# A change to a kernel

A Trainium2 kernel in Tile. Each change is traced through the code before it is run; then its result is given, and at the end why.

## The inputs

From the reference program:

~~~python
D_MODEL = 1024
BATCH = 1
SEQ = 512
DEPTH = 1
MIX_WIDTH = D_MODEL
ATTN_WIDTH = MIX_WIDTH // 2
LRU_WIDTH = MIX_WIDTH - ATTN_WIDTH
DIFF_HEAD_DIM = 64
DIFF_V_DIM = 2 * DIFF_HEAD_DIM
N_DIFF_HEADS = ATTN_WIDTH // DIFF_V_DIM
ROPE_DIM = DIFF_HEAD_DIM // 4
ROPE_THETA = 500000.0
Q_BLOCK = 128
LRU_BLOCKS = 8
LRU_BLOCK_WIDTH = LRU_WIDTH // LRU_BLOCKS
CONV_WIDTH = 4
CONV_PAD = (2, 1)
LRU_C = 8.0
N_DIRS = 2
N_KEYS = 128
N_EXPERTS = N_KEYS * N_KEYS
PEER_HEADS = 8
PEER_TOPK = 16
DIM_KEY = 128
HALF_KEY = DIM_KEY // 2
PEER_BLOCK = 128
PLE_DIM = 256
POS_OFFSET_MAX = 1024
EPS = 1e-6
Q_COLS = N_DIFF_HEADS * 2 * DIFF_HEAD_DIM
K_COLS = N_DIFF_HEADS * 2 * DIFF_HEAD_DIM
V_COLS = N_DIFF_HEADS * DIFF_V_DIM
IN_COLS = Q_COLS + K_COLS + V_COLS + 2 * LRU_WIDTH
kernel_name = "hybrid_diffattn_rglru_peer_encoder"
~~~

The reference program's inputs, by name, type and shape:

~~~text
x: float32 [1, 512, 1024]
p: float32 [1, 1, 512, 256]
positions: int32 [1, 512]
norm_mix_g: float32 [1, 1024]
w_in: float32 [1, 1024, 2560]
lambda_q1: float32 [1, 64]
lambda_k1: float32 [1, 64]
lambda_q2: float32 [1, 64]
lambda_k2: float32 [1, 64]
diff_norm_g: float32 [1, 128]
conv_w: float32 [1, 4, 512]
conv_b: float32 [1, 512]
lru_wa: float32 [1, 2, 8, 64, 64]
lru_ba: float32 [1, 2, 512]
lru_wx: float32 [1, 2, 8, 64, 64]
lru_bx: float32 [1, 2, 512]
lru_lambda: float32 [1, 2, 512]
lru_norm_g: float32 [1, 512]
w_out: float32 [1, 1024, 1024]
norm_ffn_g: float32 [1, 1024]
peer_wq: float32 [1, 1024, 1024]
peer_keys1: float32 [1, 128, 64]
peer_keys2: float32 [1, 128, 64]
peer_u: float32 [1, 16384, 1024]
peer_v: float32 [1, 16384, 1024]
norm_ple_g: float32 [1, 1024]
ple_w_gate: float32 [1, 1024, 1024]
ple_w_proj: float32 [1, 256, 1024]
final_norm_g: float32 [1024]
~~~

## The kernel

This version passes the check below.

~~~python
import math
from contextlib import ExitStack
import numpy as np
import concourse.bass as bass
import concourse.tile as tile
from concourse import mybir
from concourse.masks import make_identity
from concourse._compat import with_exitstack
F32 = mybir.dt.float32
R = mybir.dt.float32r
BF = mybir.dt.bfloat16
I32 = mybir.dt.int32
U32 = mybir.dt.uint32
AF = mybir.ActivationFunctionType
ALU = mybir.AluOpType
AX = mybir.AxisListType
PSUM = bass.MemoryType.PSUM
P = 128
D = 1024
DK = D // P
T = 512
NT = T // P
EPS = 1e-6
HEADS = 8
K = 16
ROPE_THETA = 500000.0
LAMBDA_INIT = 0.8 - 0.6 * math.exp(-0.3 * 0)
NEG = -3.0e38
ND_U, ND_V = 3, 3
TB = 16
GBUFS = 4
BG_U, BG_V, SIDE = 3.4, 1.8, 0.3
C_MIX, C_FFN, C_PLE, C_CW, C_CB, C_BA, C_BX, C_LAM, C_LNG, C_DNG = 0, 8, 16, 24, 40, 44, 52, 60, 68, 72
N_VEC = 73
ROW_LEN = [K // (a + 1) for a in range(K)]
ROW_START = [sum(ROW_LEN[:a]) for a in range(K)]
NCAND = sum(ROW_LEN)
@with_exitstack
def trunk(ctx, tc, x, xT, pT, pos, w_lru, w_qkv, w_out, w_q, keys, wab, w_gate, w_proj,
          vec, row, ut, u, v, out, dbg=None):
    nc = tc.nc
    const = ctx.enter_context(tc.tile_pool(name="const", bufs=1))
    ident = const.tile([P, P], F32, name="ident")
    make_identity(nc, ident)
    ones = const.tile([P, P], F32, name="ones")
    nc.gpsimd.memset(ones, 1.0)
    vc = const.tile([P, N_VEC], F32, name="vc")
    nc.sync.dma_start(vc, vec)
    dng = const.tile([P, 1], F32, name="dng")
    nc.vector.tensor_scalar(dng, vc[:, C_DNG:C_DNG + 1], 1.0 - LAMBDA_INIT, None, op0=ALU.mult)
    h = const.tile([P, NT, D], F32, name="h")
    rstd = const.tile([P, 4, NT], F32, name="rstd")
    def col(c):
        return vc[:, c:c + 1]
    def split(src, hi, lo, scale=None):
        nc.scalar.activation(hi, src, AF.Copy, scale=1.0 if scale is None else scale)
        if scale is None:
            nc.vector.tensor_sub(lo, src, hi.bitcast(F32))
        else:
            nc.vector.scalar_tensor_tensor(lo, src, scale, hi.bitcast(F32), op0=ALU.mult, op1=ALU.subtract)
    def mm3(ps, lh, ll, rh, rl, first, last):
        nc.tensor.matmul(ps, lhsT=lh, rhs=rh, start=first, stop=False)
        nc.tensor.matmul(ps, lhsT=lh, rhs=rl, start=False, stop=False)
        nc.tensor.matmul(ps, lhsT=ll, rhs=rh, start=False, stop=last)
    def rsqrt_mean(dst, ss, n):
        nc.vector.tensor_scalar(dst, ss, 1.0 / n, EPS, op0=ALU.mult, op1=ALU.add)
        nc.scalar.activation(dst, dst, AF.Sqrt)
        nc.vector.reciprocal(dst, dst)
    def bcast_rows(pool, ps, cols):
        for i, c in enumerate(cols):
            dg = pool.tile([P, P], F32, tag="diag", name="dg", bufs=2)
            nc.vector.tensor_scalar(dg, ident, c, None, op0=ALU.mult)
            nc.tensor.matmul(ps[:, i * P:(i + 1) * P], lhsT=ones, rhs=dg, start=True, stop=True)
    with ExitStack() as st:
        res = st.enter_context(tc.tile_pool(name="res", bufs=1))
        wk = st.enter_context(tc.tile_pool(name="wk", bufs=2))
        mm = st.enter_context(tc.tile_pool(name="mm", bufs=4, space=PSUM))
        tr = st.enter_context(tc.tile_pool(name="tr", bufs=2, space=PSUM))
        rc = st.enter_context(tc.tile_pool(name="rc", bufs=2, space=PSUM))
        qk = res.tile([P, NT, D], F32, name="qk")
        vh = res.tile([P, NT, T], R, name="vh")
        vl = res.tile([P, NT, T], R, name="vl")
        sq8 = res.tile([P, 64], F32, name="sq8")
        s1 = ExitStack()
        ga = s1.enter_context(tc.tile_pool(name="ga", bufs=1))
        uc = ga.tile([P, 4, T], F32, name="uc")
        gz = ga.tile([P, 4, T], F32, name="gz")
        gates = ga.tile([P, 16, T], F32, name="gates")
        av = ga.tile([P, 8, T], F32, name="av")
        sx = ExitStack()
        ra = sx.enter_context(tc.tile_pool(name="ra", bufs=1, side="right"))
        wr = sx.enter_context(tc.tile_pool(name="wr", bufs=2, side="right"))
        xgh = ra.tile([P, DK, T], R, name="xgh")
        xgl = ra.tile([P, DK, T], R, name="xgl")
        def lru_w(ct):
            w = wr.tile([P, DK, P], F32, tag="w", name="w", bufs=3)
            nc.sync.dma_start(w, w_lru[ct])
            wh = wr.tile([P, DK, P], R, tag="wh", name="wh")
            wl = wr.tile([P, DK, P], R, tag="wl", name="wl")
            split(w, wh, wl)
            return wh, wl
        xrs = []
        for k2 in range(4):
            xr = wr.tile([P, 2, T], F32, tag="w", name="xr", bufs=3)
            nc.sync.dma_start(xr, xT[2 * k2 * P:2 * (k2 + 1) * P, :].rearrange("(k p) t -> p k t", p=P))
            for kk in range(2):
                k = 2 * k2 + kk
                split(xr[:, kk, :], xgh[:, k, :], xgl[:, k, :], scale=col(C_MIX + k))
            if k2 == 0:
                wnext = lru_w(0)
        for t in range(NT):
            nc.scalar.dma_start(h[:, t, :], x[t * P:(t + 1) * P, :])
            nc.scalar.activation(gates[:, 12:14, :].rearrange("p a b -> p (a b)"), h[:, t, :], AF.Square,
                                 accum_out=rstd[:, 3, t:t + 1])
        rsqrt_mean(rstd[:, 0, :], rstd[:, 3, :], D)
        rb = ra.tile([P, T], F32, name="rb")
        sp = res.tile([P, 8], F32, name="sp")
        spz = res.tile([P, 8], F32, name="spz")
        spw = res.tile([P, 8], F32, name="spw")
        ncl = res.tile([P, 2, 8], F32, name="ncl")
        lam = res.tile([P, 4], F32, name="lam")
        sin = res.tile([P, NT, 8], F32, name="sin")
        cos = res.tile([P, NT, 8], F32, name="cos")
        def rates():
            lam8 = vc[:, C_LAM:C_LAM + 8]
            nc.vector.scalar_tensor_tensor(sp, lam8, -1.0, lam8, op0=ALU.mult, op1=ALU.min)
            nc.scalar.activation(spz, sp, AF.Exp)
            nc.vector.tensor_scalar(spw, spz, 2.0, None, op0=ALU.add)
            nc.vector.reciprocal(spw, spw)
            nc.vector.tensor_mul(spz, spz, spw)
            nc.vector.tensor_mul(spw, spz, spz)
            nc.vector.memset(sp, 1.0 / 21.0)
            for n in range(19, -1, -2):
                nc.vector.tensor_mul(sp, sp, spw)
                nc.vector.tensor_scalar(sp, sp, 1.0 / n, None, op0=ALU.add)
            nc.vector.tensor_mul(sp, sp, spz)
            nc.vector.tensor_scalar(spz, lam8, -1.0, 0.0, op0=ALU.mult, op1=ALU.max)
            nc.vector.scalar_tensor_tensor(sp, sp, 2.0, spz, op0=ALU.mult, op1=ALU.add)
            nc.vector.tensor_scalar(ncl[:, 0, :], sp, -8.0, None, op0=ALU.mult)
            nc.vector.tensor_scalar(ncl[:, 1, :], sp, 8.0, None, op0=ALU.mult)
            lamv = wk.tile([P, 4, 64], F32, name="lamv", bufs=1)
            nc.sync.dma_start(lamv, row[:, 0:256].to_broadcast([P, 256]).rearrange("p (a b) -> p a b", a=4))
            for m in range(2):
                nc.vector.tensor_mul(lamv[:, 2 * m, :], lamv[:, 2 * m, :], lamv[:, 2 * m + 1, :])
                nc.vector.reduce_sum(lam[:, m:m + 1], lamv[:, 2 * m, :], axis=AX.X)
            nc.scalar.activation(lam[:, 0:2], lam[:, 0:2], AF.Exp)
            nc.vector.tensor_sub(lam[:, 2:3], lam[:, 1:2], lam[:, 0:1])
            nc.vector.tensor_scalar(lam[:, 2:3], lam[:, 2:3], LAMBDA_INIT, None, op0=ALU.subtract)
        def rotary():
            posi = wk.tile([P, NT], I32, name="posi", bufs=1)
            nc.sync.dma_start(posi, pos)
            posf = wk.tile([P, NT], F32, name="posf", bufs=1)
            nc.vector.tensor_copy(posf, posi)
            invf = wk.tile([P, 8], F32, name="invf", bufs=1)
            for i in range(8):
                nc.gpsimd.memset(invf[:, i:i + 1], float(np.float32(ROPE_THETA ** (-2.0 * i / 16.0))))
            ang = wk.tile([P, NT, 8], F32, name="ang", bufs=1)
            nc.vector.tensor_tensor(ang, posf[:, :, None].to_broadcast([P, NT, 8]),
                                    invf[:, None, :].to_broadcast([P, NT, 8]), op=ALU.mult)
            rnd = wk.tile([P, NT, 8], F32, name="rnd", bufs=1)
            magic = 12582912.0
            nc.vector.tensor_scalar(rnd, ang, 1.0 / (2.0 * math.pi), magic, op0=ALU.mult, op1=ALU.add)
            nc.vector.tensor_scalar(rnd, rnd, magic, None, op0=ALU.subtract)
            tp = 2.0 * math.pi
            c1 = math.floor(tp * 2 ** 8) / 2 ** 8
            c2 = math.floor((tp - c1) * 2 ** 20) / 2 ** 20
            c3 = tp - c1 - c2
            for c in (c1, c2, c3):
                nc.vector.scalar_tensor_tensor(ang, rnd, -c, ang, op0=ALU.mult, op1=ALU.add)
            lim = 3.1415925
            nc.vector.tensor_scalar(ang, ang, lim, -lim, op0=ALU.min, op1=ALU.max)
            nc.scalar.activation(sin, ang, AF.Sin)
            nc.vector.scalar_tensor_tensor(ang, ang, -1.0, ang, op0=ALU.mult, op1=ALU.min)
            nc.vector.tensor_scalar(ang, ang, math.pi / 2, None, op0=ALU.add)
            nc.scalar.activation(cos, ang, AF.Sin)
        for ct in range(8):
            wh, wl = wnext
            if ct < 7:
                wnext = lru_w(ct + 1)
            ps = mm.tile([P, T], F32, tag="mm", name="ps")
            for k in range(DK):
                mm3(ps, wh[:, k, :], wl[:, k, :], xgh[:, k, :], xgl[:, k, :], k == 0, k == DK - 1)
            if ct == 0:
                psr = tr.tile([P, T], F32, tag="tr", name="psr")
                bcast_rows(wk, psr, [rstd[:, 0, t:t + 1] for t in range(NT)])
                nc.scalar.copy(rb, psr)
            if ct < 4:
                wa = wr.tile([P, 4, P], F32, tag="wa", name="wa")
                nc.sync.dma_start(wa, wab[ct])
                wah = wr.tile([P, 4, P], R, tag="wah", name="wah")
                wal = wr.tile([P, 4, P], R, tag="wal", name="wal")
                split(wa, wah, wal)
                up = wr.tile([P, T + 4], F32, tag="up", name="up", bufs=1)
                nc.gpsimd.memset(up, 0.0)
                nc.vector.tensor_mul(up[:, 2:T + 2], ps, rb)
                nc.scalar.activation(uc[:, ct, :], up[:, 0:T], AF.Identity,
                                     scale=col(C_CW + ct), bias=col(C_CB + ct))
                for k in range(1, 4):
                    nc.vector.scalar_tensor_tensor(uc[:, ct, :], up[:, k:k + T], col(C_CW + 4 * k + ct),
                                                   uc[:, ct, :], op0=ALU.mult, op1=ALU.add)
                uh = wr.tile([P, T], R, tag="uh", name="uh", bufs=1)
                ul = wr.tile([P, T], R, tag="ul", name="ul", bufs=1)
                split(uc[:, ct, :], uh, ul)
                for da in range(4):
                    i = da * 4 + ct
                    psg = rc.tile([P, T], F32, tag="rc", name="psg")
                    mm3(psg, wah[:, da, :], wal[:, da, :], uh, ul, True, True)
                    bias = (C_BA, C_BX)[da % 2] + (da // 2) * 4 + ct
                    nc.scalar.activation(gates[:, i, :], psg, AF.Sigmoid, bias=col(bias))
            else:
                nc.vector.tensor_mul(gz[:, ct - 4, :], ps, rb)
                if ct == 5:
                    rates()
                if ct == 6:
                    rotary()
        late_mix = []
        def recurrence():
            for ct in range(4):
                nc.scalar.activation(gz[:, ct, :], gz[:, ct, :], AF.Gelu_apprx_tanh)
            yield
            for dc in range(8):
                i = (dc // 4) * 8 + dc % 4
                nc.scalar.activation(av[:, dc, :], gates[:, i, :], AF.Exp, scale=ncl[:, 0, dc:dc + 1])
                nc.scalar.activation(gates[:, i, :], gates[:, i, :], AF.Tanh, scale=ncl[:, 1, dc:dc + 1])
                tmp = wk.tile([P, T], F32, tag="tmp", name="tmp")
                nc.vector.tensor_mul(tmp, av[:, dc, :], av[:, dc, :])
                nc.vector.scalar_tensor_tensor(gates[:, i, :], tmp, 1.0, gates[:, i, :], op0=ALU.add, op1=ALU.mult)
                nc.vector.tensor_mul(gates[:, i + 4, :], gates[:, i + 4, :], uc[:, dc % 4, :])
                yield
            for dc in range(8):
                i = (dc // 4) * 8 + dc % 4
                nc.scalar.activation(gates[:, i, :], gates[:, i, :], AF.Sqrt)
                nc.vector.tensor_mul(gates[:, i, :], gates[:, i, :], gates[:, i + 4, :])
                a_, b_, o_ = av[:, dc, :], gates[:, i, :], gates[:, i + 4, :]
                if dc >= 4:
                    a_, b_, o_ = a_[:, ::-1], b_[:, ::-1], o_[:, ::-1]
                nc.vector.tensor_tensor_scan(o_, a_, b_, 0.0, op0=ALU.mult, op1=ALU.add)
                yield
            for ct in range(4):
                nc.vector.tensor_add(gates[:, ct, :], gates[:, 4 + ct, :], gates[:, 12 + ct, :])
                nc.vector.tensor_mul(gates[:, ct, :], gates[:, ct, :], gz[:, ct, :])
                nc.scalar.activation(gz[:, ct, :], gates[:, ct, :], AF.Square)
                yield
        rg = recurrence()
        for blk in range(3):
            accs = []
            for t in range(NT):
                pst = mm.tile([P, T], F32, tag="mm", name="pst")
                accs.append(pst)
            for k2 in range(4):
                w2 = wr.tile([P, 2, T], F32, tag="w", name="w2", bufs=3)
                nc.sync.dma_start(w2, w_qkv[blk, :, 2 * k2:2 * k2 + 2, :])
                wh2 = wr.tile([P, 2, T], R, tag="wh", name="wh2")
                wl2 = wr.tile([P, 2, T], R, tag="wl", name="wl2")
                split(w2, wh2, wl2)
                for kk in range(2):
                    k = 2 * k2 + kk
                    for t in range(NT):
                        mm3(accs[t], xgh[:, k, t * P:(t + 1) * P], xgl[:, k, t * P:(t + 1) * P],
                            wh2[:, kk, :], wl2[:, kk, :], k == 0, k == DK - 1)
                for _ in range(2):
                    next(rg, None)
            for t in range(NT):
                rs = rstd[:, 0, t:t + 1]
                if blk < 2:
                    nc.scalar.activation(qk[:, t, blk * T:(blk + 1) * T], accs[t], AF.Copy, scale=rs)
                else:
                    split(accs[t], vh[:, t, :], vl[:, t, :], scale=rs)
                if blk == 1:
                    g = qk[:, t, :].rearrange("p (g d) -> p g d", d=64)
                    x1, x2 = g[:, :, 0:8], g[:, :, 8:16]
                    cb = cos[:, t, None, :].to_broadcast([P, 16, 8])
                    sb = sin[:, t, None, :].to_broadcast([P, 16, 8])
                    rt = wk.tile([P, 4, 16, 8], F32, tag="tmp", name="rt")
                    nc.vector.tensor_mul(rt[:, 0], x1, cb)
                    nc.vector.tensor_mul(rt[:, 1], x2, sb)
                    nc.vector.tensor_mul(rt[:, 2], x2, cb)
                    nc.vector.tensor_mul(rt[:, 3], x1, sb)
                    nc.vector.tensor_sub(x1, rt[:, 0], rt[:, 1])
                    nc.vector.tensor_add(x2, rt[:, 2], rt[:, 3])
        for _ in rg:
            pass
        sx.close()
        mx = st.enter_context(tc.tile_pool(name="mx", bufs=1, side="right", reuse_waits="tile"))
        mixh = mx.tile([P, DK, T], R, name="mixh")
        mixl = mx.tile([P, DK, T], R, name="mixl")
        for ct in range(4):
            split(gates[:, ct, :], mixh[:, 4 + ct, :], mixl[:, 4 + ct, :], scale=col(C_LNG + ct))
        psq = tr.tile([P, T], F32, tag="tr", name="psq")
        for t in range(NT):
            for ct in range(4):
                nc.tensor.matmul(psq[:, 2 * t:2 * t + 2], lhsT=gz[:, ct, t * P:(t + 1) * P], rhs=ones[:, 0:2],
                                 start=ct == 0, stop=ct == 3)
        nc.vector.tensor_copy(sq8[:, 0:8], psq[:, 0:8])
        rsqrt_mean(rstd[:, 1, :], sq8[:, 0:8].rearrange("p (t two) -> p t two", two=2)[:, :, 0], 512)
        s1.close()
        at = st.enter_context(tc.tile_pool(name="at", bufs=1, reuse_waits="tile"))
        aw = st.enter_context(tc.tile_pool(name="aw", bufs=2, reuse_waits="tile"))
        wo = st.enter_context(tc.tile_pool(name="wo", bufs=1, side="right", reuse_waits="tile"))
        def wo_load(half):
            woh = wo.tile([P, 4, D], R, tag="woh", name="woh")
            wol = wo.tile([P, 4, D], R, tag="wol", name="wol")
            for k in range(4):
                w = wo.tile([P, D], F32, tag="w", name="w", bufs=2)
                nc.sync.dma_start(w, w_out[(half * 4 + k) * P:(half * 4 + k + 1) * P, :])
                split(w, woh[:, k, :], wol[:, k, :])
                yield
            yield woh, wol
        def rec_out():
            for x_ in wo_load(1):
                yield
            woh, wol = x_
            for t in range(NT):
                tt = slice(t * P, (t + 1) * P)
                for n in range(2):
                    ns = slice(n * T, (n + 1) * T)
                    psb = rc.tile([P, T], F32, tag="rc", name="psb")
                    for k in range(4):
                        mm3(psb, mixh[:, 4 + k, tt], mixl[:, 4 + k, tt], woh[:, k, ns], wol[:, k, ns], k == 0, k == 3)
                    nc.vector.scalar_tensor_tensor(h[:, t, ns], psb, rstd[:, 1, t:t + 1], h[:, t, ns],
                                                   op0=ALU.mult, op1=ALU.add)
                    yield
        ro = rec_out()
        oT = at.tile([P, 4, T], F32, name="oT")
        rd = at.tile([P, 16], F32, name="rd")
        osq = at.tile([P, 4, T], F32, name="osq")
        for hd in range(4):
            qkh = aw.tile([P, 2, T], R, tag="qkh", name="qkh")
            qkl = aw.tile([P, 2, T], R, tag="qkl", name="qkl")
            for s in range(2):
                pt = tr.tile([P, T], F32, tag="tr", name="pt")
                g = s * 4 + hd
                for t in range(NT):
                    nc.tensor.transpose(pt[:, t * P:(t + 1) * P], qk[:, t, g * P:(g + 1) * P], ident)
                split(pt, qkh[:, s, :], qkl[:, s, :])
            wTh = aw.tile([P, NT, T], R, tag="wTh", name="wTh", bufs=1)
            wTl = aw.tile([P, NT, T], R, tag="wTl", name="wTl", bufs=1)
            for qt in range(NT):
                sm = aw.tile([P, 8], F32, tag="sm", name="sm", bufs=4)
                pe = aw.tile([P, 2, T], F32, tag="pe", name="pe", bufs=3)
                for m in range(2):
                    r0, r1 = m * 64, m * 64 + 64
                    pss = mm.tile([P, T], F32, tag="mm", name="pss")
                    qs = slice(qt * P, (qt + 1) * P)
                    mm3(pss, qkh[r0:r1, 0, qs], qkl[r0:r1, 0, qs], qkh[r0:r1, 1, :], qkl[r0:r1, 1, :], True, True)
                    nc.vector.reduce_max(sm[:, m:m + 1], pss, axis=AX.X)
                    nc.vector.tensor_scalar(sm[:, 2 + m:3 + m], sm[:, m:m + 1], -0.125, None, op0=ALU.mult)
                    nc.scalar.activation(pe[:, m, :], pss, AF.Exp, scale=0.125, bias=sm[:, 2 + m:3 + m],
                                         accum_out=sm[:, 4 + m:5 + m])
                nc.vector.reciprocal(sm[:, 6:8], sm[:, 4:6])
                nc.vector.tensor_mul(sm[:, 7:8], sm[:, 7:8], lam[:, 2:3])
                nc.scalar.activation(pe[:, 1, :], pe[:, 1, :], AF.Copy, scale=sm[:, 7:8])
                nc.vector.scalar_tensor_tensor(pe[:, 0, :], pe[:, 0, :], sm[:, 6:7], pe[:, 1, :],
                                               op0=ALU.mult, op1=ALU.add)
                pw = tr.tile([P, NT, P], F32, tag="tr", name="pw")
                for kt in range(NT):
                    nc.tensor.transpose(pw[:, kt, :], pe[:, 0, kt * P:(kt + 1) * P], ident)
                split(pw, wTh[:, :, qt * P:(qt + 1) * P], wTl[:, :, qt * P:(qt + 1) * P])
                next(ro, None)
            pso = mm.tile([P, T], F32, tag="mm", name="pso")
            hs = slice(hd * P, (hd + 1) * P)
            for kt in range(NT):
                mm3(pso, vh[:, kt, hs], vl[:, kt, hs], wTh[:, kt, :], wTl[:, kt, :], kt == 0, kt == NT - 1)
            nc.scalar.activation(oT[:, hd, :], pso, AF.Copy, scale=1.0)
            nc.scalar.activation(osq[:, hd, :], pso, AF.Square)
        for _ in ro:
            pass
        for x_ in wo_load(0):
            pass
        woh, wol = x_
        pq = tr.tile([P, T], F32, tag="tr", name="pq")
        for i in range(16):
            nc.tensor.matmul(pq[:, 2 * i:2 * i + 2], lhsT=osq[:, i // 4, (i % 4) * P:(i % 4 + 1) * P],
                             rhs=ones[:, 0:2], start=True, stop=True)
        nc.vector.tensor_copy(sq8[:, 0:32], pq[:, 0:32])
        rsqrt_mean(rd, sq8[:, 0:32].rearrange("p (t two) -> p t two", two=2)[:, :, 0], P)
        for hd in range(4):
            pb = tr.tile([P, T], F32, tag="tr", name="pb")
            bcast_rows(wk, pb, [rd[:, 4 * hd + t:4 * hd + t + 1] for t in range(NT)])
            nc.scalar.activation(oT[:, hd, :], oT[:, hd, :], AF.Copy, scale=dng)
            nc.vector.tensor_mul(oT[:, hd, :], oT[:, hd, :], pb)
            split(oT[:, hd, :], mixh[:, hd, :], mixl[:, hd, :])
        for t in range(NT):
            tt = slice(t * P, (t + 1) * P)
            for n in range(2):
                ns = slice(n * T, (n + 1) * T)
                psa = mm.tile([P, T], F32, tag="mm", name="psa")
                for k in range(4):
                    mm3(psa, mixh[:, k, tt], mixl[:, k, tt], woh[:, k, ns], wol[:, k, ns], k == 0, k == 3)
                nc.vector.tensor_add(h[:, t, ns], h[:, t, ns], psa)
    if dbg is not None and "h1" in dbg:
        for t in range(NT):
            nc.sync.dma_start(dbg["h1"][t * P:(t + 1) * P, :], h[:, t, :])
        if "stop" in dbg:
            return
    peer = ctx.enter_context(tc.tile_pool(name="peer", bufs=1))
    dram = ctx.enter_context(tc.tile_pool(name="dram", bufs=1, space=bass.MemoryType.DRAM))
    NU, NV = ND_U * P, ND_V * P
    NTB = NV // TB
    gd = dram.tile([NTB, P, P * TB], F32, name="gd")
    ld = dram.tile([P, P, NU], F32, name="ld")
    x2g = peer.tile([P, NT - ND_U, D], F32, name="x2g")
    qidx = peer.tile([P, NT - ND_U, P], I32, name="qidx")
    qidxv = peer.tile([P, NT - ND_V, P], I32, name="qidxv")
    qg = peer.tile([P, NT, P], F32, name="qg")
    gx = ctx.enter_context(ExitStack())
    gp = gx.enter_context(tc.tile_pool(name="gp", bufs=GBUFS))
    pss = ctx.enter_context(ExitStack())
    psu = pss.enter_context(tc.tile_pool(name="psu", bufs=2, space=PSUM))
    ux = ExitStack()
    xp = ux.enter_context(tc.tile_pool(name="xp", bufs=1))
    x2h = xp.tile([P, DK, T], R, name="x2h")
    x2l = xp.tile([P, DK, T], R, name="x2l")
    up = ux.enter_context(tc.tile_pool(name="up", bufs=2, reuse_waits="tile"))
    def u_load(j):
        ur = up.tile([P, DK, P], F32, tag="ur", name="ur", bufs=3)
        nc.sync.dma_start(ur, ut[j])
        return ur
    def u_split(ur):
        uh = up.tile([P, DK, P], R, tag="uh", name="uh")
        ul = up.tile([P, DK, P], R, tag="ul", name="ul")
        split(ur, uh, ul)
        return uh, ul
    def u_mm(uhl):
        uh, ul = uhl
        psl = psu.tile([P, NU], F32, tag="psl", name="psl")
        for k in range(DK):
            mm3(psl, uh[:, k, :], ul[:, k, :], x2h[:, k, 0:NU], x2l[:, k, 0:NU], k == 0, k == DK - 1)
        lg = up.tile([P, NU], F32, tag="lg", name="lg", bufs=3)
        nc.scalar.activation(lg, psl, AF.Gelu_apprx_tanh)
        return lg
    e0 = ExitStack()
    bp = e0.enter_context(tc.tile_pool(name="bp", bufs=1, side="right"))
    iota = bp.tile([P, P], F32, name="iota")
    nc.gpsimd.iota(iota, pattern=[[1, P]], base=0, channel_multiplier=0, allow_small_or_imprecise_dtypes=True)
    iob = bp.tile([P, K], BF, name="iob")
    nc.vector.tensor_copy(iob, iota[:, 0:K])
    starts = bp.tile([P, K], BF, name="starts")
    dstart = bp.tile([P, K], BF, name="dstart")
    for a in range(K):
        nc.gpsimd.memset(starts[:, a:a + 1], float(ROW_START[a]))
        nc.gpsimd.memset(dstart[:, a:a + 1], float(ROW_START[a] - (ROW_START[a - 1] if a else 0)))
    qh = bp.tile([P, HEADS, T], R, name="qh")
    ql = bp.tile([P, HEADS, T], R, name="ql")
    kh = bp.tile([P, 2 * P], R, name="kh")
    kl = bp.tile([P, 2 * P], R, name="kl")
    psb = e0.enter_context(tc.tile_pool(name="psb", bufs=2, space=PSUM))
    with ExitStack() as st:
        nw = st.enter_context(tc.tile_pool(name="nw", bufs=2, side="right"))
        frow = nw.tile([P, D], F32, name="frow", bufs=1)
        nc.sync.dma_start(frow, row[:, 256:256 + D].to_broadcast([P, D]))
        x2 = nw.tile([P, NT, D], F32, name="x2", bufs=1)
        for t in range(NT):
            jk = nw.tile([P, D], F32, tag="junk", name="jk", bufs=1)
            nc.scalar.activation(jk, h[:, t, :], AF.Square, accum_out=rstd[:, 3, t:t + 1])
            rsqrt_mean(rstd[:, 2, t:t + 1], rstd[:, 3, t:t + 1], D)
            nc.scalar.activation(x2[:, t, :], h[:, t, :], AF.Copy, scale=rstd[:, 2, t:t + 1])
        for k in range(DK):
            pt = psb.tile([P, T], F32, tag="tr", name="pt")
            for t in range(NT):
                nc.tensor.transpose(pt[:, t * P:(t + 1) * P], x2[:, t, k * P:(k + 1) * P], ident)
            split(pt, x2h[:, k, :], x2l[:, k, :], scale=col(C_FFN + k))
        for hd in range(HEADS):
            w = nw.tile([P, DK, P], F32, tag="w", name="w", bufs=3)
            nc.sync.dma_start(w, w_q[hd])
            wh = nw.tile([P, DK, P], R, tag="wh", name="wh")
            wl = nw.tile([P, DK, P], R, tag="wl", name="wl")
            split(w, wh, wl)
            ps = psb.tile([P, T], F32, tag="mm", name="ps", bufs=2)
            for k in range(DK):
                mm3(ps, wh[:, k, :], wl[:, k, :], x2h[:, k, :], x2l[:, k, :], k == 0, k == DK - 1)
            split(ps, qh[:, hd, :], ql[:, hd, :])
        kr = nw.tile([P, 2 * P], F32, name="kr", bufs=1)
        nc.sync.dma_start(kr, keys)
        split(kr, kh, kl)
        for t in range(ND_U, NT):
            nc.vector.tensor_mul(x2g[:, t - ND_U, :], x2[:, t, :], frow)
    bw = e0.enter_context(tc.tile_pool(name="bw", bufs=2, side="right", reuse_waits="tile"))
    def topk(t, res):
        tt = slice(t * P, (t + 1) * P)
        v12 = bw.tile([P, 2, HEADS, K], F32, tag="v12", name="v12", bufs=1)
        i12 = bw.tile([P, 2, HEADS, K], U32, tag="i12", name="i12", bufs=1)
        for hd in range(HEADS):
            pk = psb.tile([P, 2, P], F32, tag="tr", name="pk")
            mm3(pk, qh[:, hd, tt], ql[:, hd, tt], kh, kl, True, True)
            sc = bw.tile([P, 2, P], F32, tag="sc", name="sc")
            nc.scalar.copy(sc, pk)
            for f in range(2):
                s8 = sc[:, f, :]
                va, vb = v12[:, f, hd, 0:8], v12[:, f, hd, 8:16]
                nc.vector.max(va, s8)
                nc.vector.max_index(i12[:, f, hd, 0:8], va, s8)
                nc.vector.match_replace(s8, va, s8, NEG)
                nc.vector.max(vb, s8)
                nc.vector.max_index(i12[:, f, hd, 8:16], vb, s8)
                yield 1.0
        cand = bw.tile([P, HEADS, NCAND], F32, tag="cand", name="cand", bufs=1)
        a = 0
        while a < K:
            b = a + 1
            while b < K and ROW_LEN[b] == ROW_LEN[a]:
                b += 1
            n, ln = b - a, ROW_LEN[a]
            dst = cand[:, :, ROW_START[a]:ROW_START[a] + n * ln]
            if n > 1:
                dst = dst.rearrange("p h (n l) -> p h n l", l=ln)
                nc.vector.tensor_tensor(dst, v12[:, 0, :, a:b, None].to_broadcast([P, HEADS, n, ln]),
                                        v12[:, 1, :, None, 0:ln].to_broadcast([P, HEADS, n, ln]), op=ALU.add)
            else:
                nc.vector.tensor_tensor(dst, v12[:, 0, :, a:b].to_broadcast([P, HEADS, ln]),
                                        v12[:, 1, :, 0:ln], op=ALU.add)
            a = b
        yield 1.0
        tv = bw.tile([P, HEADS, K], F32, tag="tv", name="tv", bufs=1)
        tp_ = bw.tile([P, HEADS, K], U32, tag="tp", name="tp_", bufs=1)
        for hd in range(HEADS):
            c = cand[:, hd, :]
            va, vb = tv[:, hd, 0:8], tv[:, hd, 8:16]
            nc.vector.max(va, c)
            nc.vector.max_index(tp_[:, hd, 0:8], va, c)
            nc.vector.match_replace(c, va, c, NEG)
            nc.vector.max(vb, c)
            nc.vector.max_index(tp_[:, hd, 8:16], vb, c)
            if hd % 2:
                yield 1.2
        g = qg[:, t, :].rearrange("p (h k) -> p h k", h=HEADS)
        nc.vector.tensor_tensor(g, tv, tv[:, :, 0:1].to_broadcast([P, HEADS, K]), op=ALU.subtract)
        nc.scalar.activation(g, g, AF.Exp)
        gs = bw.tile([P, HEADS, 2], F32, tag="gs", name="gs")
        nc.vector.reduce_sum(gs[:, :, 0:1], g, axis=AX.X)
        nc.vector.reciprocal(gs[:, :, 1:2], gs[:, :, 0:1])
        nc.vector.tensor_tensor(g, g, gs[:, :, 1:2].to_broadcast([P, HEADS, K]), op=ALU.mult)
        yield 0.8
        S4 = [P, HEADS, K, K]
        H3 = [P, HEADS, K]
        tpb = bw.tile(H3, BF, tag="tpb", name="tpb", bufs=1)
        nc.vector.tensor_copy(tpb, tp_)
        i1f = bw.tile(H3, BF, tag="i1f", name="i1f", bufs=1)
        nc.vector.tensor_copy(i1f, i12[:, 0])
        i2b = bw.tile(H3, BF, tag="i2b", name="i2b", bufs=1)
        nc.vector.tensor_copy(i2b, i12[:, 1])
        d1 = bw.tile(H3, BF, tag="d1", name="d1", bufs=1)
        nc.vector.tensor_copy(d1[:, :, 0:1], i1f[:, :, 0:1])
        nc.vector.tensor_sub(d1[:, :, 1:K], i1f[:, :, 1:K], i1f[:, :, 0:K - 1])
        ge = bw.tile(S4, BF, tag="ge", name="ge", bufs=1)
        pr = bw.tile(S4, BF, tag="pr", name="pr", bufs=1)
        p8 = bw.tile([P, HEADS, K, 8], BF, tag="p8", name="p8", bufs=1)
        e1 = bw.tile(H3, F32, tag="e1", name="e1")
        e2 = bw.tile(H3, F32, tag="e2", name="e2")
        bq = bw.tile(H3, F32, tag="bq", name="bq", bufs=1)
        bqb = bw.tile(H3, BF, tag="bqb", name="bqb", bufs=1)
        def total(dst, src):
            nc.vector.tensor_add(p8, src[:, :, :, 0:8], src[:, :, :, 8:16])
            nc.vector.reduce_sum(dst, p8, axis=AX.X)
        nc.vector.tensor_tensor(ge, tpb[:, :, :, None].to_broadcast(S4),
                                starts[:, None, None, :].to_broadcast(S4), op=ALU.is_ge)
        yield 2.5
        nc.vector.tensor_tensor(pr, ge, d1[:, :, None, :].to_broadcast(S4), op=ALU.mult)
        total(e1, pr)
        yield 3
        nc.vector.tensor_tensor(pr, ge, dstart[:, None, None, :].to_broadcast(S4), op=ALU.mult)
        total(bq, pr)
        nc.vector.tensor_sub(bqb, tpb, bq)
        yield 3
        nc.vector.tensor_tensor(ge, bqb[:, :, :, None].to_broadcast(S4),
                                iob[:, None, None, :].to_broadcast(S4), op=ALU.is_equal)
        yield 2.2
        nc.vector.tensor_tensor(pr, ge, i2b[:, :, None, :].to_broadcast(S4), op=ALU.mult)
        total(e2, pr)
        yield 3
        f1, f2 = e1.rearrange("p h k -> p (h k)"), e2.rearrange("p h k -> p (h k)")
        if t >= ND_U:
            nc.vector.scalar_tensor_tensor(bq, e1, 128.0, e2, op0=ALU.mult, op1=ALU.add)
            nc.vector.tensor_copy(qidx[:, t - ND_U, :], bq.rearrange("p h k -> p (h k)"))
        if t >= ND_V:
            nc.vector.scalar_tensor_tensor(bq, e2, 128.0, e1, op0=ALU.mult, op1=ALU.add)
            nc.vector.tensor_copy(qidxv[:, t - ND_V, :], bq.rearrange("p h k -> p (h k)"))
        res.append((f1, f2))
        yield 0.8
    def build(t, f1, f2):
        trs = []
        for i, src in enumerate((f1, f2, qg[:, t, :])):
            pt = psb.tile([P, P], F32, tag="tr", name="ptt")
            nc.tensor.transpose(pt, src, ident)
            sT = bw.tile([P, P], F32, tag=f"sT{i}", name="sT", bufs=1)
            nc.scalar.copy(sT, pt)
            trs.append(sT)
        S3 = [P, 8, P]
        for b in range(P // TB):
            sg = bw.tile([P, P, TB], F32, tag="sg", name="sg")
            for q8 in range(0, TB, 8):
                t0 = b * TB + q8
                o1 = bw.tile(S3, F32, tag="o1", name="o1")
                nc.vector.tensor_tensor(o1, iota[:, None, :].to_broadcast(S3),
                                        trs[0][:, t0:t0 + 8, None].to_broadcast(S3), op=ALU.is_equal)
                o2 = bw.tile(S3, F32, tag="o2", name="o2")
                nc.vector.tensor_tensor(o2, iota[:, None, :].to_broadcast(S3),
                                        trs[1][:, t0:t0 + 8, None].to_broadcast(S3), op=ALU.is_equal)
                for q in range(0, 8, 4):
                    pg = psb.tile([P, 4, P], F32, tag="pg", name="pg", bufs=2)
                    for i in range(q, q + 4):
                        nc.scalar.activation(o2[:, i, :], o2[:, i, :], AF.Copy, scale=trs[2][:, t0 + i:t0 + i + 1])
                        nc.tensor.matmul(pg[:, i - q, :], lhsT=o1[:, i, :], rhs=o2[:, i, :], start=True, stop=True)
                    nc.scalar.copy(sg[:, :, q8 + q:q8 + q + 4].rearrange("p j t -> p t j"), pg)
                yield 2.2
            nc.scalar.dma_start(gd[t * (P // TB) + b], sg.rearrange("p j t -> p (j t)"))
    def u_rows(t, act, lo, hi):
        for k in range(lo, hi):
            rr = gp.tile([P, D], F32, tag="rr", name="rr")
            nc.gpsimd.indirect_dma_start(out=rr, out_offset=None, in_=u,
                                         in_offset=bass.IndirectOffsetOnAxis(ap=qidx[:, t - ND_U, k:k + 1], axis=0))
            jk = gp.tile([P, D], F32, tag="jk", name="jk", bufs=1)
            nc.vector.tensor_tensor_reduce(jk, rr, x2g[:, t - ND_U, :], 1.0, 0.0, ALU.mult, ALU.add, act[:, k:k + 1])
            yield 1.15
        nc.scalar.activation(act[:, lo:hi], act[:, lo:hi], AF.Gelu_apprx_tanh)
        nc.vector.tensor_mul(qg[:, t, lo:hi], qg[:, t, lo:hi], act[:, lo:hi])
    def v_rows(t, lo, hi):
        for k in range(lo, hi):
            rr = gp.tile([P, D], F32, tag="rr", name="rr")
            nc.gpsimd.indirect_dma_start(out=rr, out_offset=None, in_=v,
                                         in_offset=bass.IndirectOffsetOnAxis(ap=qidxv[:, t - ND_V, k:k + 1], axis=0))
            nc.vector.scalar_tensor_tensor(h[:, t, :], rr, qg[:, t, k:k + 1], h[:, t, :],
                                           op0=ALU.mult, op1=ALU.add)
            yield 1.15
    def early(ts):
        for t in ts:
            res = []
            yield from topk(t, res)
            if t < ND_U:
                yield from build(t, *res[0])
            elif t < ND_V:
                act = gp.tile([P, P], F32, tag="act", name="act", bufs=1)
                yield from u_rows(t, act, 0, P)
                yield from build(t, *res[0])
    def rows():
        for t in range(ND_V, NT):
            act = gp.tile([P, P], F32, tag="act", name="act", bufs=1)
            for c in range(0, P, 16):
                yield from u_rows(t, act, c, c + 16)
                yield from v_rows(t, c, c + 16)
    def beside(main, side, ratio):
        debt = 0.0
        for c in main:
            yield c
            debt += c * ratio
            while debt > 0:
                d = next(side, None)
                if d is None:
                    break
                debt -= d
                yield d
    class Background:
        def __init__(self, gen):
            self.gen, self.debt, self.done = gen, 0.0, False
        def run(self, us):
            self.debt += us
            while self.debt > 0 and not self.done:
                c = next(self.gen, None)
                if c is None:
                    self.done = True
                else:
                    self.debt -= c
    side = rows()
    first = list(range(NT - 1, ND_V - 1, -1))
    rest = [t for t in range(NT - 1, -1, -1) if t < ND_V]
    bg = Background(early(first))
    bg.run(1e9)
    bg = Background(beside(early(rest), side, SIDE))
    nxt = u_split(u_load(0))
    for j in range(P):
        cur = nxt
        if j + 1 < P:
            nxt = u_split(u_load(j + 1))
        lg = u_mm(cur)
        nc.scalar.dma_start(ld[j], lg)
        bg.run(BG_U)
    bg.run(1e9)
    e0.close()
    ux.close()
    vx = ctx.enter_context(ExitStack())
    vp = vx.enter_context(tc.tile_pool(name="vp", bufs=2, side="right", reuse_waits="tile"))
    psv = pss.enter_context(tc.tile_pool(name="psv", bufs=1, space=PSUM, reuse_waits="tile"))
    acc = [[psv.tile([P, T], F32, name=f"acc{t}{n}") for n in range(2)] for t in range(ND_V)]
    JC, LC = 8, 4
    chunk = {}
    def v_load(j):
        vr = vp.tile([P, D], F32, tag="vr", name="vr", bufs=3)
        nc.sync.dma_start(vr, v[j * P:(j + 1) * P, :])
        if j % JC == 0:
            gc = vp.tile([P, NTB, JC, TB], F32, tag="gc", name="gc")
            nc.sync.dma_start(gc, gd[:, :, j * TB:(j + JC) * TB].rearrange("b p (j t) -> p b j t", t=TB))
            chunk["g"] = gc
        if j % LC == 0:
            lc = vp.tile([P, LC, NU], F32, tag="lc", name="lc")
            nc.sync.dma_start(lc, ld[j:j + LC].rearrange("j p t -> p j t"))
            chunk["l"] = lc
        return vr, chunk["g"][:, :, j % JC, :], chunk["l"][:, j % LC, :]
    def v_prep(vr, gj, lg):
        vh = vp.tile([P, D], R, tag="vh", name="vh")
        vl = vp.tile([P, D], R, tag="vl", name="vl")
        split(vr, vh, vl)
        am = vp.tile([P, NTB, TB], F32, tag="am", name="am")
        nbu = NU // TB
        nc.vector.tensor_mul(am[:, 0:nbu, :], lg.rearrange("p (b t) -> p b t", t=TB), gj[:, 0:nbu, :])
        if NV > NU:
            nc.vector.tensor_copy(am[:, nbu:, :], gj[:, nbu:, :])
        am = am.rearrange("p b t -> p (b t)")
        ah = vp.tile([P, NV], R, tag="ah", name="ah")
        al = vp.tile([P, NV], R, tag="al", name="al")
        split(am, ah, al)
        return vh, vl, ah, al
    def v_mm(j, vh, vl, ah, al):
        for t in range(ND_V):
            tt = slice(t * P, (t + 1) * P)
            for n in range(2):
                ns = slice(n * T, (n + 1) * T)
                mm3(acc[t][n], ah[:, tt], al[:, tt], vh[:, ns], vl[:, ns], j == 0, j == P - 1)
    wt = ctx.enter_context(tc.tile_pool(name="wt", bufs=1, reuse_waits="tile"))
    wgh = wt.tile([P, DK, D], R, name="wgh")
    wgl = wt.tile([P, DK, D], R, name="wgl")
    pp = wt.tile([P, NT, D], F32, name="pp")
    gple = wt.tile([P, D], F32, name="gple")
    gfin = wt.tile([P, D], F32, name="gfin")
    def prepare():
        nc.sync.dma_start(gple, row[:, 256 + D:256 + 2 * D].to_broadcast([P, D]))
        nc.sync.dma_start(gfin, row[:, 256 + 2 * D:256 + 3 * D].to_broadcast([P, D]))
        for t in range(NT):
            for n in range(2):
                ns = slice(n * T, (n + 1) * T)
                psp = psu.tile([P, T], F32, tag="psl", name="psp")
                ph, pl = wgh[:, 0:2, 0:T], wgl[:, 0:2, 0:T]
                wph, wpl = wgh[:, 2:4, :], wgl[:, 2:4, :]
                if t == 0 and n == 0:
                    for k in range(2):
                        w = gp.tile([P, D], F32, tag="rr", name="w")
                        nc.sync.dma_start(w[:, 0:T], pT[k * P:(k + 1) * P, :])
                        split(w[:, 0:T], ph[:, k, :], pl[:, k, :])
                        w = gp.tile([P, D], F32, tag="rr", name="w")
                        nc.sync.dma_start(w, w_proj[k * P:(k + 1) * P, :])
                        split(w, wph[:, k, :], wpl[:, k, :])
                        yield 1.8
                tt = slice(t * P, (t + 1) * P)
                for k in range(2):
                    mm3(psp, ph[:, k, tt], pl[:, k, tt], wph[:, k, ns], wpl[:, k, ns], k == 0, k == 1)
                nc.scalar.copy(pp[:, t, ns], psp)
                yield 0.5
        for k in range(DK):
            w = gp.tile([P, D], F32, tag="rr", name="w")
            nc.sync.dma_start(w, w_gate[k * P:(k + 1) * P, :])
            split(w, wgh[:, k, :], wgl[:, k, :])
            yield 1.2
    def finish(t, pool, tag, psp, ptag):
        sm = wt.tile([P, 4], F32, tag="sm", name="sm", bufs=2)
        x3 = pool.tile([P, D], F32, tag=tag, name="x3")
        nc.scalar.activation(x3, h[:, t, :], AF.Square, accum_out=sm[:, 0:1])
        rsqrt_mean(sm[:, 1:2], sm[:, 0:1], D)
        nc.vector.scalar_tensor_tensor(x3, h[:, t, :], sm[:, 1:2], gple, op0=ALU.mult, op1=ALU.mult)
        yield 1.5
        x3h = pool.tile([P, DK, P], R, tag=tag, name="x3h")
        x3l = pool.tile([P, DK, P], R, tag=tag, name="x3l")
        for k2 in range(2):
            pt = psp.tile([P, 4, P], F32, tag=ptag, name="pt")
            for k in range(4):
                nc.tensor.transpose(pt[:, k, :], x3[:, (4 * k2 + k) * P:(4 * k2 + k + 1) * P], ident)
            split(pt, x3h[:, 4 * k2:4 * k2 + 4, :], x3l[:, 4 * k2:4 * k2 + 4, :])
            yield 0.7
        sg = pool.tile([P, D], F32, tag=tag, name="sg")
        for n in range(2):
            ns = slice(n * T, (n + 1) * T)
            psg = psp.tile([P, T], F32, tag=ptag, name="psg")
            for k in range(DK):
                mm3(psg, x3h[:, k, :], x3l[:, k, :], wgh[:, k, ns], wgl[:, k, ns], k == 0, k == DK - 1)
            nc.scalar.activation(sg[:, ns], psg, AF.Sigmoid)
            nc.vector.tensor_mul(sg[:, ns], sg[:, ns], pp[:, t, ns])
            nc.vector.tensor_add(h[:, t, ns], h[:, t, ns], sg[:, ns])
            yield 1.2
        nc.scalar.activation(sg, h[:, t, :], AF.Square, accum_out=sm[:, 2:3])
        rsqrt_mean(sm[:, 3:4], sm[:, 2:3], D)
        nc.vector.scalar_tensor_tensor(sg, h[:, t, :], sm[:, 3:4], gfin, op0=ALU.mult, op1=ALU.mult)
        nc.sync.dma_start(out[t * P:(t + 1) * P, :], sg)
        yield 1.5
    def late():
        yield from side
        yield from prepare()
        for t in range(ND_V, NT):
            yield from finish(t, gp, "rr", psu, "psl")
    bg = Background(late())
    vld = v_load(0)
    vn = v_prep(*vld)
    for j in range(P):
        vcur = vn
        if j + 1 < P:
            vn = v_prep(*v_load(j + 1))
        v_mm(j, *vcur)
        bg.run(BG_V)
    bg.run(1e9)
    vx.close()
    tl = ctx.enter_context(tc.tile_pool(name="tl", bufs=6, side="right", reuse_waits="tile"))
    for t in range(ND_V):
        for n in range(2):
            ns = slice(n * T, (n + 1) * T)
            nc.vector.tensor_add(h[:, t, ns], h[:, t, ns], acc[t][n])
    pss.close()
    pst = ctx.enter_context(tc.tile_pool(name="pst", bufs=6, space=PSUM, reuse_waits="tile"))
    gens = [finish(t, tl, "tl", pst, "pt") for t in range(ND_V)]
    for t in range(ND_V):
        for _ in gens[t]:
            pass
def layout(i):
    c = np.ascontiguousarray
    def f(name):
        return np.asarray(i[name])
    x = f("x")[0]
    w_in = f("w_in")[0]
    k1, k2 = f("peer_keys1")[0], f("peer_keys2")[0]
    keys = np.zeros((P, 2 * P), x.dtype)
    keys[0:64, 0:P] = k1.T
    keys[64:P, P:2 * P] = k2.T
    wab = np.zeros((P, 2, 2, 4, P), x.dtype)
    for d in range(2):
        for a, nm in enumerate(("lru_wa", "lru_wx")):
            w = f(nm)[0, d]
            for ct in range(4):
                wab[0:64, d, a, ct, 0:64] = w[2 * ct]
                wab[64:P, d, a, ct, 64:P] = w[2 * ct + 1]
    def pc(a):
        return a.reshape(-1, P).T
    vec = np.concatenate([
        pc(f("norm_mix_g")[0]), pc(f("norm_ffn_g")[0]), pc(f("norm_ple_g")[0]),
        pc(f("conv_w")[0]), pc(f("conv_b")[0]), pc(f("lru_ba")[0]), pc(f("lru_bx")[0]),
        pc(f("lru_lambda")[0]), pc(f("lru_norm_g")[0]), pc(f("diff_norm_g")[0])], axis=1)
    row = np.concatenate([f("lambda_q1")[0], f("lambda_k1")[0], f("lambda_q2")[0], f("lambda_k2")[0],
                          f("norm_ffn_g")[0], f("norm_ple_g")[0], f("final_norm_g")])[None]
    return {
        "x": c(x),
        "xT": c(x.T),
        "pT": c(f("p")[0, 0].T),
        "pos": c(f("positions")[0].reshape(NT, P).T),
        "w_lru": c(w_in[:, 1536:].reshape(DK, P, 8, P).transpose(2, 1, 0, 3)),
        "w_qkv": c(w_in[:, :1536].reshape(DK, P, 3, T).transpose(2, 1, 0, 3)),
        "w_out": c(f("w_out")[0]),
        "w_q": c(f("peer_wq")[0].reshape(DK, P, HEADS, P).transpose(2, 1, 0, 3)),
        "keys": keys,
        "wab": c(wab.reshape(P, 4, 4, P).transpose(2, 0, 1, 3)),
        "w_gate": c(f("ple_w_gate")[0]),
        "w_proj": c(f("ple_w_proj")[0]),
        "vec": c(vec),
        "row": c(row),
        "ut": c(f("peer_u")[0].reshape(P, P, DK, P).transpose(1, 3, 2, 0)),
        "u": c(f("peer_u")[0]),
        "v": c(f("peer_v")[0].reshape(P, P, D).transpose(1, 0, 2).reshape(P * P, D)),
    }
def kernel(**inputs):
    import concourse.bacc as _bacc
    from concourse.bass_utils import run_bass_kernel_spmd as _run
    nc = _bacc.Bacc("TRN2", target_bir_lowering=False, num_devices=1)
    arrays, args = {}, []
    for name, a in layout(inputs).items():
        arrays[f"in_{name}_dram"] = a
        args.append(nc.dram_tensor(f"in_{name}_dram", a.shape, mybir.dt.from_np(a.dtype), kind="ExternalInput").ap())
    args.append(nc.dram_tensor("out_0_dram", (T, D), F32, kind="ExternalOutput").ap())
    with tile.TileContext(nc) as tc:
        trunk(tc, *args)
    r = _run(nc, [arrays], core_ids=[0])
    return r.results[0]["out_0_dram"].reshape(1, T, D)
~~~

## The check

Each version is built for the chip and then run in the instruction-level simulator with its race detector on. The run must end, and the outputs must be finite and agree with the reference within bounds. A version can fail by a data race, a semaphore race, a deadlock, NaN or inf, wrong values, a read of memory that it has not written, or a refusal by the build. The simulator fills memory that was never written with NaN and refuses most reads of bytes that still belong to an earlier tile. Tile gives a tile its slot at its first write; tiles of one tag take their slots in the order in which the code first writes them, while other ready work may be reordered; a deadlock over slots is found when the kernel is built.

## Change 1, to the kernel above

~~~diff
--- before.py
+++ after.py
@@ -29,7 +29,7 @@
 ND_U, ND_V = 3, 3
 TB = 16
 GBUFS = 4
-BG_U, BG_V, SIDE = 3.4, 1.8, 0.3
+BG_U, BG_V, SIDE = 3.6, 1.1, 0.55
 C_MIX, C_FFN, C_PLE, C_CW, C_CB, C_BA, C_BX, C_LAM, C_LNG, C_DNG = 0, 8, 16, 24, 40, 44, 52, 60, 68, 72
 N_VEC = 73
 ROW_LEN = [K // (a + 1) for a in range(K)]
@@ -586,24 +586,33 @@
             nc.scalar.copy(sT, pt)
             trs.append(sT)
         S3 = [P, 8, P]
-        for b in range(P // TB):
-            sg = bw.tile([P, P, TB], F32, tag="sg", name="sg")
-            for q8 in range(0, TB, 8):
-                t0 = b * TB + q8
-                o1 = bw.tile(S3, F32, tag="o1", name="o1")
-                nc.vector.tensor_tensor(o1, iota[:, None, :].to_broadcast(S3),
-                                        trs[0][:, t0:t0 + 8, None].to_broadcast(S3), op=ALU.is_equal)
-                o2 = bw.tile(S3, F32, tag="o2", name="o2")
-                nc.vector.tensor_tensor(o2, iota[:, None, :].to_broadcast(S3),
-                                        trs[1][:, t0:t0 + 8, None].to_broadcast(S3), op=ALU.is_equal)
-                for q in range(0, 8, 4):
-                    pg = psb.tile([P, 4, P], F32, tag="pg", name="pg", bufs=2)
-                    for i in range(q, q + 4):
-                        nc.scalar.activation(o2[:, i, :], o2[:, i, :], AF.Copy, scale=trs[2][:, t0 + i:t0 + i + 1])
-                        nc.tensor.matmul(pg[:, i - q, :], lhsT=o1[:, i, :], rhs=o2[:, i, :], start=True, stop=True)
-                    nc.scalar.copy(sg[:, :, q8 + q:q8 + q + 4].rearrange("p j t -> p t j"), pg)
-                yield 2.2
-            nc.scalar.dma_start(gd[t * (P // TB) + b], sg.rearrange("p j t -> p (j t)"))
+        def hot(t0):
+            o1 = bw.tile(S3, F32, tag="o1", name="o1")
+            nc.vector.tensor_tensor(o1, iota[:, None, :].to_broadcast(S3),
+                                    trs[0][:, t0:t0 + 8, None].to_broadcast(S3), op=ALU.is_equal)
+            o2 = bw.tile(S3, F32, tag="o2", name="o2")
+            nc.vector.tensor_tensor(o2, iota[:, None, :].to_broadcast(S3),
+                                    trs[1][:, t0:t0 + 8, None].to_broadcast(S3), op=ALU.is_equal)
+            for i in range(8):
+                nc.scalar.activation(o2[:, i, :], o2[:, i, :], AF.Copy, scale=trs[2][:, t0 + i:t0 + i + 1])
+            return o1, o2
+        o12 = hot(0)
+        yield 2.3
+        for t0 in range(0, P, 8):
+            if t0 % TB == 0:
+                sg = bw.tile([P, P, TB], F32, tag="sg", name="sg")
+            o1, o2 = o12
+            if t0 + 8 < P:
+                o12 = hot(t0 + 8)
+            for q in range(0, 8, 4):
+                pg = psb.tile([P, 4, P], F32, tag="pg", name="pg", bufs=2)
+                for i in range(q, q + 4):
+                    nc.tensor.matmul(pg[:, i - q, :], lhsT=o1[:, i, :], rhs=o2[:, i, :], start=True, stop=True)
+                s0 = t0 % TB + q
+                nc.scalar.copy(sg[:, :, s0:s0 + 4].rearrange("p j t -> p t j"), pg)
+            if (t0 + 8) % TB == 0:
+                nc.scalar.dma_start(gd[(t * P + t0) // TB], sg.rearrange("p j t -> p (j t)"))
+            yield 2.3
     def u_rows(t, act, lo, hi):
         for k in range(lo, hi):
             rr = gp.tile([P, D], F32, tag="rr", name="rr")
@@ -622,16 +631,32 @@
             nc.vector.scalar_tensor_tensor(h[:, t, :], rr, qg[:, t, k:k + 1], h[:, t, :],
                                            op0=ALU.mult, op1=ALU.add)
             yield 1.15
-    def early(ts):
-        for t in ts:
-            res = []
-            yield from topk(t, res)
-            if t < ND_U:
-                yield from build(t, *res[0])
-            elif t < ND_V:
-                act = gp.tile([P, P], F32, tag="act", name="act", bufs=1)
-                yield from u_rows(t, act, 0, P)
-                yield from build(t, *res[0])
+    def weave(*gens):
+        spent = [[0.0, i, g] for i, g in enumerate(gens)]
+        while spent:
+            m = min(spent)
+            c = next(m[2], None)
+            if c is None:
+                spent.remove(m)
+            else:
+                m[0] += c
+                yield c
+    def early():
+        res = {t: [] for t in range(NT)}
+        for t in range(NT - 1, ND_V - 1, -1):
+            yield from topk(t, res[t])
+        yield from beside(making(res), side, SIDE)
+    def making(res):
+        yield from topk(0, res[0])
+        for t in range(ND_U):
+            if t + 1 < ND_V:
+                yield from weave(build(t, *res[t][0]), topk(t + 1, res[t + 1]))
+            else:
+                yield from build(t, *res[t][0])
+        for t in range(ND_U, ND_V):
+            act = gp.tile([P, P], F32, tag="act", name="act", bufs=1)
+            yield from u_rows(t, act, 0, P)
+            yield from build(t, *res[t][0])
     def rows():
         for t in range(ND_V, NT):
             act = gp.tile([P, P], F32, tag="act", name="act", bufs=1)
@@ -661,11 +686,7 @@
                 else:
                     self.debt -= c
     side = rows()
-    first = list(range(NT - 1, ND_V - 1, -1))
-    rest = [t for t in range(NT - 1, -1, -1) if t < ND_V]
-    bg = Background(early(first))
-    bg.run(1e9)
-    bg = Background(beside(early(rest), side, SIDE))
+    bg = Background(early())
     nxt = u_split(u_load(0))
     for j in range(P):
         cur = nxt
@@ -803,9 +824,8 @@
     pss.close()
     pst = ctx.enter_context(tc.tile_pool(name="pst", bufs=6, space=PSUM, reuse_waits="tile"))
     gens = [finish(t, tl, "tl", pst, "pt") for t in range(ND_V)]
-    for t in range(ND_V):
-        for _ in gens[t]:
-            pass
+    while gens:
+        gens = [g for g in gens if next(g, None) is not None]
 def layout(i):
     c = np.ascontiguousarray
     def f(name):
~~~

### Trace

1. The hunks, in order.
   - Constants: `BG_U, BG_V, SIDE` become 3.6, 1.1, 0.55. They only pace the generators.
   - `build`: the one-hot work moves into `hot(t0)` and runs one group of eight ahead. Tags `o1`, `o2` (two slots each), `sg` (two), `pg` (PSUM, two) and the DRAM index of `gd`.
   - `early` is rewritten with `weave` and `making`; `topk(t+1)` is interleaved with `build(t)`. Tags of pool `bw`, PSUM tag `tr` of `psb`, tiles `e1`, `e2`.
   - `bg` setup: one `Background(early())`; `topk(3)` no longer runs before the U loop.
   - Tail: the three `finish` generators advance round robin instead of one after another. Tags `tl` (pool of 6), `pt` (PSUM, 6), `sm` in `wt`.

2. Does `hot` overrun two slots of `o1` and `o2`? `hot(0)` takes slot 0. Trip t0=0 issues `hot(8)` into slot 1, then the matmuls read slot 0. Trip t0=8 issues `hot(16)`, which needs slot 0; its readers, the matmuls of trip 0, are already written before it. Middle trip t0=64: `hot(72)` takes the slot of group 56, last read in trip 56. Trip t0=112 issues `hot(120)`; trip 120 issues none because of `if t0 + 8 < P`. Every slot wait points at earlier code, so no cycle forms.

3. Is the `gd` index right? The store runs at t0 = 8, 24, ..., 120. For t=1, t0=8: (128+8)//16 = 8, which is `t * 8 + 0`. For t=2, t0=120: (256+120)//16 = 23, the last of NTB = 384/16 = 24. `s0 = t0 % TB + q` gives 0, 4 in even groups and 8, 12 in odd ones, so all 16 columns of `sg` are written before the store. Values match the old loop.

4. PSUM: each `pg` is 4·128·4 = 2048 bytes, one bank. Four matmuls with `start=True` write disjoint columns and nothing accumulates afterwards, so the bit clearing over the bank, which the Trainium skill's PSUM page describes, costs nothing. Banks: `tr` 2, `mm` 2, `pg` 2, `psl` 2, eight as before.

5. `weave`: can `min(spent)` compare generators? The entries are `[cost, i, g]` with distinct `i`, so ties end at `i`. `spent.remove(m)` likewise never reaches two different generators. Arguments `*res[t][0]` are evaluated when the call is made: `res[0]` is filled by `topk(0, ...)` first, `res[1]` is filled because the weave runs to exhaustion, and `build(2, ...)` runs alone since `t + 1 < ND_V` fails at 3.

6. Slots inside the weave. `e1` and `e2` have two slots: topk(3) slot 0, topk(0) slot 1, topk(1) slot 0, topk(2) slot 1. `build(0)` goes first in the weave and reads `f1`, `f2` in its transposes before its first yield, long before topk(1) reaches its `e1`. The `bufs=1` tags of `topk` serve one `topk` at a time; `sT0..2` serve one `build` at a time. `tr` tiles are drained by a copy directly after their writes, in both generators. `side` reads `qidx` and `qg[:, 3]` only after topk(3) is written, since `beside` starts after it. This part closes.

7. Does the work still finish before the pools close? `bg.run(1e9)` stands before `e0.close()`, and `late` first drains `side`; `bg.run(1e9)` stands before `vx.close()`. The pacing constants cannot drop work.

8. The tail. `gens = [g for g in gens if next(g, None) is not None]` gives each generator one step per round. The yields of `finish` are 1.5, 0.7, 0.7, 1.2, 1.2, 1.5, so none is dropped early. First question: does `tl` with six slots carry three generators with four tiles each? First writes in code order: round 1 x3_0, x3_1, x3_2; round 2 x3h_0, x3l_0, x3h_1, x3l_1, x3h_2, x3l_2; round 4 sg_0, sg_1, sg_2. Six slots are full at x3h_1. x3l_1 waits for x3_0, whose last reads are the k2=1 transposes of generator 0 in round 3. These need no new `tl` tile, only a `pt` slot, and the six `pt` tiles of rounds 2 and 3 fit. Reordering can let them run. So `tl` taken alone can resolve.

9. Second question: `sm = wt.tile([P, 4], F32, tag="sm", name="sm", bufs=2)`. There are two slots, and round 1 now opens three of them. The earlier `finish(3, ...)` is complete, so both slots become free. sm_0 and sm_1 take them. sm_2 must wait for the release of sm_0 or sm_1. Last access of sm_0: `nc.vector.scalar_tensor_tensor(sg, h[:, t, :], sm[:, 3:4], gfin, ...)`, in the last step of generator 0, round 6.

10. Can generator 0 be brought to its end while sm_2 waits? The first write of sm_2 is `nc.scalar.activation(x3, h[:, t, :], AF.Square, accum_out=sm[:, 0:1])`, which is also the first write of x3_2. So x3_2 is not first written until sm_2 has its slot. Tiles of one tag are first written in code order, and x3h_0 follows x3_2 in tag `tl`. Generator 0's `split(pt, x3h..., x3l...)` is therefore held behind that activation.

11. The loop: sm_2 waits for the release of sm_0 or sm_1; sm_0 waits for the end of generator 0; that end needs sg_0, which needs the gate matmuls on x3h_0 and x3l_0; x3h_0 waits in tag order for x3_2; x3_2 waits with its instruction for sm_2. No other ready work breaks it: generator 1's sm_1 is in the same position, since x3h_1 also stands behind x3_2. The old tail ran each generator to its end, so at most two `sm` tiles were ever wanted and each one's readers preceded the third.

12. Weighing. The weave, the pipelined `build` and the `gd` index close by slots and numbers. The tail has a cycle over `sm` and `tl` that depends on no timing, and such a cycle is found when the kernel is built, before any value is computed. The forecast is a slot deadlock in the three interleaved `finish` generators.

Verdict before the run: it deadlocks (chance of passing: 4 in 100).

### Result

The version deadlocked.

~~~text
DeadlockException: Deadlock detected!
Tile sm_14599 (needed by I-14601, InstActivation from kernel.py::776) is waiting for a slot of tag 'sm' (without tag= or offset=, a tile's tag is its name) of pool 'wt' (bufs=2); all of that tag's slots are held by sm_14585, sm_14592.
If the tiles on a line above must be live at the same time, raise bufs= for their tag or give some of them another tag.
  line 882, in kernel: with tile.TileContext(nc) as tc:
~~~

## Trying a fix

Steps 9 to 11 found it: sm_14599 is generator 2's `sm`, needed by I-14601, its first `Square` activation; sm_14585 and sm_14592, of generators 0 and 1, hold both slots. Interleaving three `finish` generators requires three slots, so `bufs=3` supplies one each and keeps the interleaving.

~~~diff
--- before.py
+++ after.py
@@ -772,5 +772,5 @@
             yield 1.2
     def finish(t, pool, tag, psp, ptag):
-        sm = wt.tile([P, 4], F32, tag="sm", name="sm", bufs=2)
+        sm = wt.tile([P, 4], F32, tag="sm", name="sm", bufs=3)
         x3 = pool.tile([P, D], F32, tag=tag, name="x3")
         nc.scalar.activation(x3, h[:, t, :], AF.Square, accum_out=sm[:, 0:1])
~~~

With three slots, x3_2 can be written. The next risk is `tl`: its six slots turn over because the second transposes release the x3 tiles, and the n=1 matmuls release x3h_0 and x3l_0 for sg_0 while `pt` has a fourth slot for them. The extra 16-byte `sm` row, even padded to 128 bytes, fits beside `vp`, where about 2 KiB of 208 KiB remain. A scheduling cycle in `tl` is the main doubt. Chance of passing: 87 in 100.

The patched version passed the check.

The run confirms that three `sm` slots end the deadlock and that `tl` with six slots resolves in this tail, as step 8 and the forecast argued; the patched version was not run on a chip. The patch cures the fault, keeps all three `finish` generators interleaved, and gives up one small slot in `wt`. No hunk was run alone, so the others pass only together. The printed code shows no second place to mend.

## Why change 1 failed

The deciding rule comes from the check's description: tiles of one tag are first written in the order in which the code writes them. An instruction that waits for a slot of one tag can therefore hold back another tag whose tile it also writes first. Before the change, `for _ in gens[t]: pass` ended each generator before the next began, which protected `bufs=2`.

On a chip. The build stops while the instructions are being ordered, so no program exists and nothing reaches a chip.

The trace in hindsight. Steps 9 to 11 decided it, and they hold: the message confirms the tag, the pool and the activation that waits. Step 8's finding that `tl` alone can resolve was open after the first result, and the patched version, which leaves `tl` at six, bears it out. The patched version keeps the same `build`, `weave` and `early` lines that steps 2 to 7 traced and passes, so the doubts of those steps close for the check.

To carry over. When generators that ran one after another are advanced in turn, count for each tag how many tiles are live at once against `bufs`, including small tiles read again in the last step. Check too whether an instruction that waits for one tag is also the first write of a tile in another.
